# A change to a kernel

A Trainium2 kernel in raw Bass. Each change is traced through the code before it is run; then its result is given, and at the end why.

## The inputs

From the reference program:

~~~python
D_MODEL = 2048
BATCH = 1
SEQ = 256
DEPTH = 1
MIX_WIDTH = D_MODEL
POOL_WIDTH = MIX_WIDTH // 2
POOL_WINDOWS = (2, 4, 8, 16)
POOL_GROUP = POOL_WIDTH // len(POOL_WINDOWS)
ATTN_WIDTH = MIX_WIDTH - POOL_WIDTH
HEAD_DIM = 128
N_HEADS = ATTN_WIDTH // HEAD_DIM
DILATED_PATTERNS = ((128, 1), (512, 4), (2048, 16))
MAX_WINDOW = max(w for w, _ in DILATED_PATTERNS)
Q_BLOCK = 128
IN_WIDTH = POOL_WIDTH + 3 * ATTN_WIDTH
D_FF = 4 * D_MODEL
NORM_EPS = 1e-6
N_MEM = 256
D_MIX = D_MODEL
D_DELTA = D_MIX // 2
D_CONV = D_MIX - D_DELTA
DN_HEADS = 8
DN_HEAD_DIM = D_DELTA // DN_HEADS
DN_CONV_W = 4
DN_CHUNK = 64
CF_CONV_W = 31
XA_HEADS = 4
XA_HEAD_DIM = D_MODEL // XA_HEADS
D_FF_2 = 4 * D_MODEL
EPS = 1e-6
D_IN = 4 * D_DELTA + 2 * DN_HEADS + 2 * D_CONV
_drawn_inputs = setup_inputs
def setup_inputs(seed=0):
    out = dict(first_inputs(seed))
    for name, value in second_inputs(seed + 1).items():
        if name != "x":
            out[name + "_2"] = value
    return out
def setup_inputs(seed=0):
    import zlib
    import numpy as np
    out = dict(_drawn_inputs(seed))
    spreads = {}
    factors = {'norm_mix_g_2': 3.596,
     'dn_norm_g_2': 8.0,
     'cf_dw_b_2': 3.221,
     'cf_ln_g_2': 20.3,
     'cf_ln_b_2': 23.556,
     'norm_xa_g_2': 8.0,
     'norm_mem_g_2': 8.0,
     'norm_mlp_g_2': 12.62,
     'norm_final_g_2': 22.649}
    for name, (base, spread) in spreads.items():
        noise = np.random.default_rng([zlib.crc32(name.encode()), seed]).standard_normal(out[name].shape)
        drawn = base * np.exp(spread * noise) if base else spread * noise
        out[name] = __import__('jax').numpy.asarray(drawn.astype(out[name].dtype))
    for name, factor in factors.items():
        out[name] = (out[name] * factor).astype(out[name].dtype)
    return out
~~~

## The kernel

This version passes the check below. Parts that the changes do not touch are left out, as marked.

~~~python
from contextlib import ExitStack
import numpy as np
import concourse.bass as bass
from concourse import mybir
F32 = mybir.dt.float32
F32R = mybir.dt.float32r
ACT = mybir.ActivationFunctionType
ALU = mybir.AluOpType
AX_X = mybir.AxisListType.X
P = 128
T = 256
TT = T // P
# ... lines 13 to 18 left out
COLS = 1024
BANK = 512
STEP = 2
# ... lines 22 to 24 left out
SIDE = 32
HEADS = 8
HD = 128
CHUNK = 64
# ... lines 29 to 34 left out
XHD = D // XHEADS
# ... lines 36 to 38 left out
LEVELS = 6
# ... lines 40 to 42 left out
    same = (i[:, None] // CHUNK) == (i[None, :] // CHUNK)
# ... lines 44 to 68 left out
class Own:
    def __init__(self, eng, sem):
        self.eng, self.sem, self.n = eng, sem, 0
    def mark(self, ins):
        self.n += 1
        ins.then_inc(self.sem, 1)
    def wait(self):
        self.eng.wait_ge(self.sem, self.n)
def build(nc, x, mem, vectors, squares, alibi, pool_avg, w_in, pool_w, pool_scale, w_out, w_up, w_down,
          final_g, w_in2, a_log, dt_bias, w_out2, wq, wk, wv, wo, w1, w2, final_g2, out):
    ctx = ExitStack()
    with ctx:
# ... lines 81 to 85 left out
        def at(name, shape, where, dtype=F32):
# ... lines 87 to 93 left out
        SQ = at("squares", [P, 11, P], 112)
# ... lines 95 to 103 left out
        IDENT, TRI, SAME, NEGMASK, ONES = (SQ[:, n, :] for n in range(5))
# ... lines 105 to 170 left out
        LT = units_at("lower_t", 5)
        ATT = units_at("attn_t", 4)
        XT = units_at("inverse_t", 3)
        PAIRS = HEADS
        XP = at("inverse", [P, PAIRS, P], slot(0))
        XM = at("inverse_half", [P, PAIRS, P], slot(0) + 4)
        WL = at("level_product", [P, PAIRS, P], slot(7))
        XN = at("inverse_half_t", [P, PAIRS, P], slot(7) + 4)
        OFF_DIAGONAL = at("level_masks", [P, LEVELS - 2, P], slot(10) + 4)
# ... lines 180 to 224 left out
        ps = ctx.enter_context(nc.psum_tensor("ps", [P, 8, BANK], F32))
# ... lines 226 to 330 left out
        w_done = sem("w_done")
        wl_ready = sem("wl_ready")
        xw_done = sem("xw_done")
        inv_done = sem("inv_done")
        inv_a = sem("inv_a")
# ... lines 336 to 445 left out
        def move(eng, name, tokens, landed, before):
# ... lines 447 to 458 left out
            for i in tokens:
                for g in range(P // SIDE):
                    if name in ("bq", "bv"):
                        eng.dma_start(rs[g * SIDE:(g + 1) * SIDE, i].rearrange("p t h c -> p (t h c)"),
                                      rt[i * SIDE:(i + 1) * SIDE, g].rearrange("p t h c -> p (t h c)")).then_inc(landed, 16)
                    else:
                        eng.dma_start(rs[g * SIDE:(g + 1) * SIDE, :, i].rearrange("p t m r -> p t (m r)"),
                                      rt[i * SIDE:(i + 1) * SIDE, :, g * T:(g + 1) * T]).then_inc(landed, 16)
# ... lines 467 to 483 left out
            k = CONV * QK_TILES + n * HEADS + c
            return VEC[:, 1, k:k + 1]
        def dw_tap(j, c):
            k = j * HEADS + c
# ... lines 488 to 493 stand in the diff
            sp.dma_start(SQ[:, 0, :], squares[:, 0, :]).then_inc(gains_landed, 16)
            sp.dma_start(VEC_RAW[:, 0, :], vectors[0]).then_inc(gains_landed, 16)
            def load(s, src):
                if s >= NRAW:
# ... lines 498 to 504 left out
            def load_x(n, first, end):
                cols = slice(first * P, end * P)
                sp.dma_start(X[:, :, cols], x.rearrange("(t p) d -> p t d", p=P)[:, :, cols]).then_inc(x_landed[n], 16)
            def load_mlp(m, s0, p_m, h, up, down):
                rows = down.rearrange("(h s j p) n -> h s p j n", h=2, j=STEP, p=P)
                for half in range(2):
# ... lines 511 to 519 left out
                    for d in range(2):
                        for k in range(HK // STEP):
                            load(h0 + 4 * PS + d * (HK // STEP) + k, rows[half, k, :, :, d * COLS:(d + 1) * COLS])
# ... lines 523 to 552 left out
            sp.dma_start(OFF_DIAGONAL[:], squares[:, 11:, :]).then_inc(sq_landed, 16)
# ... lines 554 to 575 left out
        def _(pool):
# ... lines 577 to 585 left out
            def root(n, width, power=None, times=None):
                cols = slice(TT * n, TT * n + TT)
                power = halves[:, 0:TT] if power is None else power
                pool.wait_ge(sq_done, TT * (n + 1))
                own.mark(pool.tensor_scalar(ms[:, cols], ss[:, cols], 1.0 / width, EPS, ALU.mult, ALU.add))
                own.wait()
                pool.wait_ge(halves_ready, 2)
                last = pool.tensor_tensor(rstd[:, cols], ms[:, cols], power, ALU.pow)
                if times is not None:
                    own.mark(last)
                    own.wait()
                    last = pool.tensor_tensor(rstd[:, cols], rstd[:, cols], rstd[:, TT * times:TT * times + TT], ALU.mult)
# ... lines 598 to 666 left out
            for t in range(TT):
                col = slice(TT * N_F2 + t, TT * N_F2 + t + 1)
                part = ss_part[:, t:t + 1]
# ... lines 670 to 678 left out
        def _(pe):
            def gains_turn():
                pe.wait_ge(gains_landed, 32)
                pe.transpose(ps[:, 0, 0:P], VEC_RAW[:, 0, :], IDENT).then_inc(vec_turned, 1)
# ... lines 683 to 835 left out
            def turn_rows(src, group, done):
                for c in range(HEADS):
                    for t in range(TT):
                        last = pe.transpose(ps[:, 4 * group + c // 2, (c % 2) * T + t * P:(c % 2) * T + (t + 1) * P], src(c, t), IDENT)
# ... lines 840 to 845 left out
            def turn_probs(h):
# ... lines 847 to 850 left out
                pe.transpose(ps[:, 2 + s, 0:P], S1[:, s, 0:P], IDENT)
                pe.transpose(ps[:, 2 + s, P:T], S1[:, s, P:T], IDENT)
                pe.transpose(ps[:, 2 + s, T:NS], S1[:, s, T:NS], IDENT).then_inc(probs_turned, 1)
# ... lines 854 to 904 left out
            gemm_pass(S_OUT, P_OUT, during_out_a, H_OUT)
            gemm_pass(S_OUT + PS, P_OUT + 1)
            mlp(0, S_MLP, P_MLP, H_MLP)
            def turn_back(src, group, done):
                for t in range(TT):
# ... lines 910 to 918 stand in the diff
                    stationary(H_IN2)
                    pe.wait_ge(ba_split, 2)
                    for f in range(KT):
                        if f:
                            pe.matmul(ps[0:NBA, 4, 0:T], BAW[:, f, 0:NBA], HLO[:, f, :], start=False, stop=False)
# ... lines 924 to 927 left out
                elif (k, j) == (PS - 1, 0):
                    pe.wait_ge(ba_columns, 1)
                    for t in range(TT):
                        last = pe.transpose(ps[:, 5, 2 * t * NBA:2 * (t + 1) * NBA], BAT[0:2 * NBA, t * P:(t + 1) * P], IDENT[0:2 * NBA, 0:2 * NBA])
# ... lines 932 to 945 left out
            def during_v(k, j):
                if (k, j) == (2, 0):
                    left(P_IN2 + 1)
                    pe.transpose(ps[0:U16, 4, 0:P], gcs[:].rearrange("p t h -> p (t h)"), IDENT).then_inc(rows_ready, 1)
            def during_z(k, j):
                if (k, j) == (1, 0):
                    left(P_IN2 + 2)
                    pe.wait_ge(silu_ready, 2)
                    turn_back(COUT, 0, conv_back)
            def during_ga(k, j):
# ... lines 956 to 962 stand in the diff
                if k == 2:
                    left(P_IN2 + 3)
                    pe.wait_ge(qn_ready, 1)
                    turn_rows(lambda h, t: QTOK[:, t, h * HD:(h + 1) * HD], 1, qk2_turned)
                elif k == 3:
# ... lines 968 to 982 left out
                        t, h = u // HEADS, u % HEADS
                        last = pe.matmul(ps[:, 4 + u // 4, (u % 4) * P:(u % 4 + 1) * P],
                                         KT2[:, h, t * P:(t + 1) * P], with_[:, h, t * P:(t + 1) * P], start=True, stop=True)
                    last.then_inc(gram_done, 1)
            def during_gb(k, j):
# ... lines 988 to 1003 stand in the diff
                if k == 4:
                    pe.wait_ge(ht_lo, KT * (H_MEM + 1))
                    pe.wait_ge(v_ready, 1)
                    for u in range(U16):
                        t, h = u // HEADS, u % HEADS
                        last = pe.matmul(ps[:, 4 + u // 4, (u % 4) * P:(u % 4 + 1) * P], XT[:, u, :], VTOK[:, t, h * HD:(h + 1) * HD], start=True, stop=True)
                    last.then_inc(uw_done, 1)
                elif k == 5:
                    pe.wait_ge(uw_ready, 1)
                    pe.wait_ge(kbg_ready, 1)
                    for h in range(HEADS):
                        for t in range(TT):
                            last = pe.matmul(ps[:, 4 + h // 2, (h % 2) * T + t * P:(h % 2) * T + (t + 1) * P],
                                             KBG[:, t, h, :], XT[:, t * HEADS + h, :], start=True, stop=True)
                    last.then_inc(uw_done, 1)
            def during_wk1(k, j):
# ... lines 1020 to 1023 left out
                rows = slice(r, r + CHUNK)
                if k == 0:
                    return
                if k % 2 == 0:
# ... lines 1028 to 1031 left out
                    other = slice(CHUNK - r, P - r)
                    for h in range(HEADS):
                        tokens = slice(t * P + r, t * P + r + CHUNK)
                        pe.matmul(ps[rows, 4 + h // 4, (h % 4) * P:(h % 4 + 1) * P], WT[:, h, tokens], ST[:, h, :], start=True, stop=True)
                        last = pe.matmul(ps[other, 6 + h // 4, (h % 4) * P:(h % 4 + 1) * P], QT2[:, h, tokens], ST[:, h, :], start=True, stop=True)
                    last.then_inc(ws_done, 1)
                else:
# ... lines 1039 to 1044 left out
                    if n + 1 < T // CHUNK:
                        for h in range(HEADS):
                            last = pe.matmul(ps[:, 4 + h // 4, (h % 4) * P:(h % 4 + 1) * P], KTOK[rows, t, h * HD:(h + 1) * HD], U[rows, t, h, :], start=True, stop=True)
# ... lines 1048 to 1087 left out
            pe.wait_ge(inv_a, 2)
# ... lines 1089 to 1162 left out
        def _(act):
            own = Own(act, act_own)
            def split_next(s):
# ... lines 1166 to 1171 left out
                act.activation(WHI[:, s % NSPLIT], RAW[:, s % NRAW], ACT.Copy).then_inc(hi_ready, 1)
# ... lines 1173 to 1177 left out
            def split_tiles(h, g, first, end, group):
                for k in range(first, end):
                    act.wait_ge(turned, TURNED[h] + k // 2 + 1)
                    v = ps[:, 4 * group + (k % 8) // 2, (k % 2) * T:(k % 2 + 1) * T]
                    if g is None:
                        act.activation(HHI[:, k, :], v, ACT.Copy).then_inc(ht_hi, 1)
                    else:
                        act.activation(HHI[:, k, :], v, ACT.Copy, scale=gain(g(k))).then_inc(ht_hi, 1)
            def split_blocks(h, g0, half):
                wait_landed(act, (h, half))
                for m in range(KT // 2):
                    k = KT // 2 * half + m
                    act.activation(HHI[:, k, :].rearrange("p (j r) -> p j r", r=SIDE),
                                   blocks_of((h, half))[1][:, :, :, m, :].rearrange("p t i r -> p (t i) r"), ACT.Copy, scale=gain(g0 + k)).then_inc(ht_hi, 1)
            def left(s_end, p, t, dst, func=ACT.Copy, norm=None):
# ... lines 1193 to 1197 left out
                scale = 1.0
                if norm is not None:
                    act.wait_ge(rstd_ready, norm + 1)
                    scale = rstd_of(norm, t)
                act.activation(dst, ps[:, g:g + 2, :].rearrange("p b n -> p (b n)"), func, scale=scale).then_inc((out0, out1)[t], 1)
# ... lines 1203 to 1205 left out
            def mlp(m, s_m, p_m, norm, h, g_of):
                for half in range(2):
                    s0, p0, q0 = s_m + half * HALF_STEPS, p_m + half * HALF_PASSES, 8 * m + 4 * half
                    def hidden_hi(p):
                        act.wait_ge(hidden_squared, q0 + p + 1)
                        for t in range(TT):
                            act.activation(AHI[:, 8 * p:8 * p + 8, t * P:(t + 1) * P].rearrange("p m (i r) -> p m i r", r=SIDE),
                                           RS[:, t].rearrange("p i m r -> p m i r"), ACT.Copy).then_inc(at_hi, 1)
# ... lines 1214 to 1235 left out
            def turned_probs(h):
# ... lines 1237 to 1240 left out
                act.activation(PT1[:, s, :], ps[:, 2 + s, 0:NS], ACT.Copy).then_inc(pt_ready, 1)
# ... lines 1242 to 1247 left out
            act.activation(WHI[:, 0, 0], RAW[:, 0, 0], ACT.Copy).then_inc(first_hi, 1)
            act.wait_ge(raw_landed[0], 16)
            act.activation(WHI[:, 0, 1], RAW[:, 0, 1], ACT.Copy).then_inc(hi_ready, 1)
            split_tiles(H_IN, lambda k: G_IN + k, STEP, 2 * STEP, 1)
            for n in range(4):
                for k in range(PS):
# ... lines 1254 to 1264 left out
                    elif n in (1, 2) and k == 5:
                        wait_landed(act, ("aq", "ak")[n - 1])
                        act.activation((QT, KTT)[n - 1][:].rearrange("p h (j r) -> p h j r", r=SIDE),
                                       RS_U[:].rearrange("p t i m r -> p m (t i) r"), ACT.Copy).then_inc((qt_ready, kt_ready)[n - 1], 1)
# ... lines 1269 to 1283 left out
            for n in range(2):
                for k in range(PS):
                    if n > 0 or k >= AHEAD:
                        split_next(S_OUT + n * PS + k)
                    if (n, k) == (0, 2):
                        act.wait_ge(pooled, 1)
                        act.activation(DT[:].rearrange("p h t -> p (h t)"), ps[:, 4:8, :].rearrange("p b n -> p (b n)"), ACT.Copy).then_inc(pooled_ready, 1)
# ... lines 1291 to 1302 left out
            act.activation(BAW[:, :, 0:NBA], BARAW[:], ACT.Copy).then_inc(ba_split, 1)
            flat_low = ps[:, 0:4, :].rearrange("p b n -> p (b n)")
            flat_high = ps[:, 4:8, :].rearrange("p b n -> p (b n)")
            def conv_load(n):
# ... lines 1307 to 1310 left out
                act.activation(CIN[:, :, CONV - 1:].rearrange("p c (j r) -> p c j r", r=SIDE), RS[:].rearrange("p t i m r -> p m (t i) r"), ACT.Copy).then_inc(cin_ready, 1)
# ... lines 1312 to 1314 left out
            def back_store(n, dst):
                wait_landed(act, ("bq", None, "bv")[n])
                act.activation(dst[:, 0, :].rearrange("p (h i c) -> p h i c", h=HEADS, c=SIDE),
                               (RS_BQ, None, RS_BV)[n][:, :, 0].rearrange("p i h c -> p h i c"), ACT.Copy).then_inc(sec0, 1)
            def conv_store(dst, group):
                act.wait_ge(conv_back, 1)
                act.activation(dst[:, 0, :], ps[:, 4 * group:4 * group + 2, :].rearrange("p b n -> p (b n)"), ACT.Copy).then_inc(sec0, 1)
# ... lines 1322 to 1337 left out
            for k in range(PS):
# ... lines 1339 to 1341 left out
                elif k == 1:
# ... lines 1343 to 1347 left out
                    act.activation(sp_e[:], sp_e[:], ACT.Exp, scale=-1.0).then_inc(spe_ready, 1)
                elif k == 3:
                    conv_load(0)
                elif k == 5:
                    act.wait_ge(gate_summed, 1)
                    act.activation(egl[:].rearrange("p (t b) h -> p b t h", b=2), ps[:, 0:2, 32:48].rearrange("p b (t h) -> p b t h", h=HEADS), ACT.Exp)
                    act.activation(gcs[:].rearrange("p t h -> p (t h)"), ps[:, 0, 0:U16], ACT.Copy).then_inc(gcs_ready, 1)
# ... lines 1355 to 1361 left out
            for k in range(PS):
# ... lines 1363 to 1367 left out
                elif k in (4, 5):
                    if k == 4:
                        act.wait_ge(rows_ready, 1)
                        act.activation(GROWS[0:U16, :], ps[0:U16, 4, 0:P], ACT.Copy).then_inc(diag_ready, 1)
# ... lines 1372 to 1390 left out
            for k in range(PS):
# ... lines 1392 to 1395 left out
                if k in (2, 3, 4):
                    act.wait_ge(qk2_turned, k - 1)
                    dst = (QT2, KT2, KBT)[k - 2]
                    act.activation(dst[:].rearrange("p h t -> p (h t)"), flat_high, ACT.Copy).then_inc(qk2_ready, 1)
# ... lines 1400 to 1403 left out
                    act.activation(DEC[:], DEC[:], ACT.Exp).then_inc(decay_ready, 1)
            for k in range(PS):
                split_next(S_IN2 + 5 * PS + k)
                if k == 0:
                    left(S_IN2 + 5 * PS, P_IN2 + 4, 0, GA[:, 0, :], norm=N_IN2)
# ... lines 1409 to 1421 stand in the diff
                if k == 0:
                    left(S_KV, P_IN2 + 5, 0, GBT[:, 0, :], ACT.Sigmoid, N_IN2)
                    split_turned(H_MEM, lambda k: G_MEM + k, 0, 1)
                    left(S_KV, P_IN2 + 5, 1, GBT[:, 1, :], ACT.Sigmoid, N_IN2)
                elif k == 2:
                    split_turned(H_MEM, lambda k: G_MEM + k, 1, 1)
                elif k == 3:
                    wait_landed(act, "gl")
                    act.wait_ge(pad31_ready, 1)
                    act.activation(CIN31[:, :, DW - 1:].rearrange("p c (j r) -> p c j r", r=SIDE), RS_U[:].rearrange("p t i m r -> p m (t i) r"), ACT.Copy).then_inc(c31_in, 1)
                    act.wait_ge(c31_in, 1)
                    act.wait_ge(bke_ready, 1)
                    for t in range(TT):
                        for h in range(HEADS):
                            last = act.activation(KBG[:, t, h, :], KTOK[:, t, h * HD:(h + 1) * HD], ACT.Copy, scale=bke[:, t, h:h + 1])
                    last.then_inc(kbg_ready, 1)
                elif k == 4:
                    act.wait_ge(uw_done, 1)
                    act.activation(U[:].rearrange("p t h d -> p (t h d)"), flat_high, ACT.Copy).then_inc(uw_ready, 1)
                elif k == 5:
                    act.wait_ge(uw_done, 2)
                    act.activation(WT[:].rearrange("p h t -> p (h t)"), flat_high, ACT.Copy).then_inc(uw_ready, 1)
                elif k == 6:
                    act.wait_ge(kbg_ready, 1)
                    act.wait_ge(exps_ready, 1)
                    for t in range(TT):
                        for h in range(HEADS):
                            v = KTOK[:, t, h * HD:(h + 1) * HD]
                            last = act.activation(v, v, ACT.Copy, scale=kd[:, t, h:h + 1])
                    last.then_inc(kdec_ready, 1)
            for k in range(PS):
# ... lines 1453 to 1456 left out
                if k == 1:
                    act.wait_ge(state_done, 1)
                    act.activation(ST[:], ps[:, 4:6, :].rearrange("p b (h d) -> p (b h) d", d=HD), ACT.Copy).then_inc(state_ready, 1)
                elif k == 3:
                    act.wait_ge(attn_done, 1)
                    act.activation(O[0:CHUNK, 0], ps[0:CHUNK, 6:8, :].rearrange("p b (h d) -> p (b h) d", d=HD), ACT.Copy).then_inc(qs_ready, 1)
                elif k % 2 == 0 and k:
                    n = k // 2
                    t, rows = n // 2, slice(CHUNK * (n % 2), CHUNK * (n % 2) + CHUNK)
                    other = slice(CHUNK - rows.start, P - rows.start)
                    act.wait_ge(ws_done, n)
                    act.activation(O[rows, t], ps[other, 6:8, :].rearrange("p b (h d) -> p (b h) d", d=HD), ACT.Copy).then_inc(qs_ready, 1)
            for k in range(PS):
# ... lines 1470 to 1482 left out
                if k in (5, 6):
                    t = k - 5
                    for h in range(HEADS):
                        u = t * HEADS + h
                        last = act.activation(O[:, t, h, :], O[:, t, h, :], ACT.Copy, scale=orst[:, u:u + 1])
# ... lines 1488 to 1495 left out
            for k in range(PS):
# ... lines 1497 to 1503 left out
                elif k in (3, 4):
                    act.wait_ge(c_final, k - 2)
                    for c in range(4 * k - 12, 4 * k - 8):
                        act.activation(CS[:, c, :], COUT31[:, c, :], ACT.Silu, scale=dw_vec(1, c), bias=dw_vec(2, c)).then_inc(cs_ready, 1)
                        act.wait_ge(cs_ready, c + 1)
                        act.activation(HHI[:, HEADS + c, :], CS[:, c, :], ACT.Copy).then_inc(ht_hi, 1)
            for k in range(PS):
                split_next(S_OUT2 + PS + k)
                if k in (1, 3):
                    n = (k - 1) // 2
                    wait_landed(act, ("xk0", "xk1")[n])
                    act.activation(KXT[:, 8 * n:8 * n + 8, :].rearrange("p h (j r) -> p h j r", r=SIDE),
                                   (RS_XQ, RS_U)[n][:].rearrange("p t i m r -> p m (t i) r"), ACT.Copy).then_inc(kx_ready, 1)
                elif k == 6:
                    split_blocks(H_XQ, G_XQ, 0)
            def xprobs_of(h, b0):
# ... lines 1520 to 1523 left out
                for q in range(TT):
                    last = act.activation(PX[:, s, q, :], ps[:, b0 + s, q * T:(q + 1) * T], ACT.Exp, bias=nmax[:, s, q:q + 1],
                                          scale=float(XHD) ** -0.5, accum_out=den[:, h, q:q + 1])
                last.then_inc(xprobs, 1)
            def xturned_probs(h, b0):
# ... lines 1529 to 1532 left out
                act.activation(PXT[:, s].rearrange("p k t -> p (k t)"), ps[:, b0 + 2 + s, :], ACT.Copy).then_inc(xpt, 1)
            for n in range(2):
                for k in range(PS):
# ... lines 1536 to 1543 left out
                    elif (n, k) == (1, 2):
                        act.wait_ge(kx_turned, 1)
                        act.activation(QXT[:, 0:8, :].rearrange("p k t -> p (k t)"), flat_high, ACT.Copy).then_inc(kx_ready, 1)
# ... lines 1547 to 1556 left out
            act.activation(QXT[:, 8:16, :].rearrange("p k t -> p (k t)"), flat_low, ACT.Copy).then_inc(kx_ready, 1)
# ... lines 1558 to 1577 left out
            def scale_early(t, c):
# ... lines 1579 to 1581 left out
                act.activation(v, v, ACT.Copy, scale=rstd_of(N_F2, t)).then_inc(early_final, 1)
# ... lines 1583 to 1593 left out
        def _(dve):
            own = Own(dve, dve_own)
            def split_next(s):
# ... lines 1597 to 1600 left out
                dve.tensor_tensor(WLO[:, s % NRAW], RAW[:, s % NRAW], WHI[:, s % NSPLIT].bitcast(F32), ALU.subtract).then_inc(lo_ready, 1)
            def split_turned(h, g, half, group):
                split_tiles(h, g, KT // 2 * half, KT // 2 * (half + 1), group)
            def split_tiles(h, g, first, end, group):
                for k in range(first, end):
                    dve.wait_ge(ht_hi, KT * h + k // 2 * 2 + 2)
                    v = ps[:, 4 * group + (k % 8) // 2, (k % 2) * T:(k % 2 + 1) * T]
                    if g is None:
                        dve.tensor_tensor(HLO[:, k, :], v, HHI[:, k, :].bitcast(F32), ALU.subtract).then_inc(ht_lo, 1)
                    else:
                        dve.scalar_tensor_tensor(HLO[:, k, :], v, gain(g(k)), HHI[:, k, :].bitcast(F32), ALU.mult, ALU.subtract).then_inc(ht_lo, 1)
            def turn(name, rows, p):
                if name in RT_AFTER:
                    wait_landed(dve, RT_AFTER[name])
                for t, o in enumerate((out0, out1)):
                    dve.wait_ge(o, p + 1)
                    dve.transpose(blocks_of(name)[0][:, t, :].rearrange("p (g m r) -> p g m r", g=P // SIDE, r=SIDE),
                                  rows[:, t, :].rearrange("p (m g r) -> p g m r", g=P // SIDE, r=SIDE)).then_inc(blocks_turned, 1)
            def turn_residual(h, half):
                turn((h, half), X[:, :, COLS * half:COLS * (half + 1)], X_PASS[h] + half)
            def turn_conv(name, n):
# ... lines 1622 to 1624 left out
                for t in range(TT):
                    dve.transpose(blocks_of(name)[0][:, :, t],
                                  COUT[:, :, t * P:(t + 1) * P].rearrange("p h (j r) -> p j h r", r=SIDE)).then_inc(blocks_turned, 1)
            def split_blocks(h, g0, half):
                for m in range(KT // 2):
                    k = KT // 2 * half + m
                    dve.wait_ge(ht_hi, KT * h + k // 2 * 2 + 2)
                    dve.scalar_tensor_tensor(HLO[:, k, :].rearrange("p (j r) -> p j r", r=SIDE),
                                             blocks_of((h, half))[1][:, :, :, m, :].rearrange("p t i r -> p (t i) r"), gain(g0 + k),
                                             HHI[:, k, :].bitcast(F32).rearrange("p (j r) -> p j r", r=SIDE),
                                             ALU.mult, ALU.subtract).then_inc(ht_lo, 1)
# ... lines 1636 to 1643 left out
            def add_residual(s_end, p, c0):
                for t, o in enumerate((out0, out1)):
# ... lines 1646 to 1651 left out
                    dve.tensor_tensor(v, ps[:, g:g + 2, :].rearrange("p b n -> p (b n)"), v, ALU.add).then_inc(o, 1)
# ... lines 1653 to 1655 left out
            def add_scaled(s_end, p, c0, norm):
                dve.wait_ge(rstd_ready, norm + 1)
                for t, o in enumerate((out0, out1)):
# ... lines 1659 to 1664 left out
                    dve.scalar_tensor_tensor(v, ps[:, g:g + 2, :].rearrange("p b n -> p (b n)"), rstd_of(norm, t), v, ALU.mult, ALU.add).then_inc(o, 1)
# ... lines 1666 to 1668 left out
            def mlp(m, s_m, p_m, norm, h, g_of):
                for half in range(2):
                    s0, p0, q0 = s_m + half * HALF_STEPS, p_m + half * HALF_PASSES, 8 * m + 4 * half
                    def turned_blocks(p):
                        g = 4 * GROUPS[p0 + p]
                        wait_landed(dve, RT_AFTER["m", q0 + p])
                        for t, o in enumerate((out0, out1)):
# ... lines 1676 to 1680 left out
                            dve.transpose(RT[:, t, :].rearrange("p (g m r) -> p g m r", g=P // SIDE, r=SIDE),
                                          columns.rearrange("p (m g r) -> p g m r", g=P // SIDE, r=SIDE)).then_inc(o, 1)
# ... lines 1683 to 1686 left out
                    def hidden_lo(p):
                        for t in range(TT):
                            dve.wait_ge(at_hi, TT * (q0 + p) + t + 1)
                            tiles = slice(8 * p, 8 * p + 8), slice(t * P, (t + 1) * P)
                            dve.tensor_tensor(ALO[:, tiles[0], tiles[1]].rearrange("p m (i r) -> p m i r", r=SIDE),
                                              RS[:, t].rearrange("p i m r -> p m i r"),
                                              AHI[:, tiles[0], tiles[1]].bitcast(F32).rearrange("p m (i r) -> p m i r", r=SIDE), ALU.subtract).then_inc(at_lo, 1)
# ... lines 1694 to 1756 left out
            dve.tensor_tensor(WLO[:, 0, 0], RAW[:, 0, 0], WHI[:, 0, 0].bitcast(F32), ALU.subtract).then_inc(first_lo, 1)
            dve.wait_ge(hi_ready, 1)
            dve.tensor_tensor(WLO[:, 0, 1], RAW[:, 0, 1], WHI[:, 0, 1].bitcast(F32), ALU.subtract).then_inc(lo_ready, 1)
# ... lines 1760 to 1814 left out
            dve.tensor_tensor(BAW[:, :, NBA:], BARAW[:], BAW[:, :, 0:NBA].bitcast(F32), ALU.subtract).then_inc(ba_split, 1)
            low = ps[:, 0:4, :].rearrange("p b n -> p (b n)")
            high = ps[:, 4:8, :].rearrange("p b n -> p (b n)")
            def conv4_tap(n, j):
# ... lines 1819 to 1824 left out
                for c in range(HEADS):
# ... lines 1826 to 1828 left out
                    else:
                        if c == 0:
                            own.wait()
                        last = dve.scalar_tensor_tensor(COUT[:, c, :], src, weight, COUT[:, c, :], ALU.mult, ALU.add)
                    if j < CONV - 1:
                        own.mark(last)
                if j == CONV - 1:
                    last.then_inc(conv_done, 1)
            def conv31_taps(first, end):
                for j in range(first, end):
                    for c in range(HEADS):
                        src = CIN31[:, c, j:j + T]
                        if j == 0:
                            last = dve.tensor_scalar(COUT31[:, c, :], src, dw_tap(j, c), dw_vec(0, c), ALU.mult, ALU.add)
                        else:
                            if c == 0:
                                dve.wait_ge(c31_own, HEADS * j)
                            last = dve.scalar_tensor_tensor(COUT31[:, c, :], src, dw_tap(j, c), COUT31[:, c, :], ALU.mult, ALU.add)
# ... lines 1847 to 1849 left out
            def back_store(n, dst):
                wait_landed(dve, ("bq", None, "bv")[n])
                dve.tensor_copy(dst[:, 1, :].rearrange("p (h i c) -> p h i c", h=HEADS, c=SIDE),
# ... lines 1853 to 1862 left out
            def sum_squares(n):
                dve.wait_ge(l2_sq, n + 1)
                dve.tensor_reduce(l2[:, n, :], SQT[:].rearrange("p t h d -> p (t h) d"), AX_X, ALU.add).then_inc(l2_sum, 1)
            def softplus_gate():
                dve.wait_ge(spe_ready, 1)
                own.mark(dve.tensor_scalar(sp_z[:], sp_e[:], 2.0, None, ALU.add))
                own.wait()
                own.mark(dve.reciprocal(sp_z[:], sp_z[:]))
                own.wait()
                own.mark(dve.tensor_tensor(sp_z[:], sp_z[:], sp_e[:], ALU.mult))
                own.wait()
                own.mark(dve.tensor_tensor(sp_q[:], sp_z[:], sp_z[:], ALU.mult))
                own.wait()
                own.mark(dve.tensor_scalar(sp_p[:], sp_q[:], 1.0 / (2 * LOG_TERMS - 1), None, ALU.mult))
                for n in range(LOG_TERMS - 2, 0, -1):
                    own.wait()
                    own.mark(dve.scalar_tensor_tensor(sp_p[:], sp_p[:], 1.0 / (2 * n + 1), sp_q[:], ALU.add, ALU.mult))
                own.wait()
                own.mark(dve.scalar_tensor_tensor(sp_p[:], sp_p[:], 1.0, sp_z[:], ALU.add, ALU.mult))
                own.mark(dve.tensor_scalar(adt[:], adt[:], 0.0, None, ALU.max))
                own.wait()
                own.mark(dve.scalar_tensor_tensor(sp_p[:], sp_p[:], 2.0, adt[:], ALU.mult, ALU.add))
                own.wait()
# ... lines 1886 to 1893 stand in the diff
                return units.rearrange("p u c -> p (u c)")
            def halves_of(lv):
                return each_pair(SQ[:, 5 + lv, :])
            high_units = ps[:, 4:8, :].rearrange("p b (u c) -> p (b u) c", c=P)
            for k in range(AHEAD, PS):
# ... lines 1899 to 1908 left out
                elif k == 7:
                    dve.wait_ge(ba_turned, 1)
                    dve.wait_ge(rstd_ready, N_IN2 + 1)
                    for t in range(TT):
                        own.mark(dve.tensor_scalar(ba[:, t, :], ps[:, 5, (2 * t + 1) * NBA:2 * (t + 1) * NBA], rstd_of(N_IN2, t), None, ALU.mult))
                    own.wait()
                    for t in range(TT):
                        last = dve.scalar_tensor_tensor(ba[:, t, :], ps[:, 5, 2 * t * NBA:(2 * t + 1) * NBA], rstd_of(N_IN2, t), ba[:, t, :], ALU.mult, ALU.add)
                    last.then_inc(ba_out, 1)
            for k in range(PS):
                split_next(S_IN2 + PS + k)
                if k == 0:
# ... lines 1921 to 1923 left out
                    own.mark(dve.tensor_tensor(adt[:], ba[:, :, HEADS:NBA], dtb[:].unsqueeze(1).broadcast_to([P, TT, HEADS]), ALU.add))
# ... lines 1925 to 1929 left out
                elif 3 <= k < 3 + CONV:
                    if k == 6:
                        dve.wait_ge(gcs_ready, 1)
                        dve.tensor_tensor(kd[:].rearrange("p t h -> p (t h)"), ps[:, 0, 16:16 + U16], gcs[:].rearrange("p t h -> p (t h)"), ALU.subtract).then_inc(kd_sub, 1)
# ... lines 1934 to 1965 left out
            for k in range(PS):
# ... lines 1967 to 1978 left out
                elif k == 4:
                    dve.wait_ge(gates_landed, 64)
                    own.mark(dve.tensor_tensor(DEC[:], DEC[:], gcs[:].rearrange("p t h -> p (t h)").unsqueeze(2).broadcast_to([P, U16, P]), ALU.subtract))
                elif k == 5:
# ... lines 1983 to 1986 left out
                    dve.tensor_tensor(DEC[:], DEC[:], NEGMASK.unsqueeze(1).broadcast_to([P, U16, P]), ALU.add).then_inc(decsub_ready, 1)
                elif k in (6, 7):
                    dve.wait_ge(gram_done, k - 5)
                    dve.wait_ge(decay_ready, 1)
                    dst = LT if k == 6 else ATT
                    dve.tensor_tensor(dst[:].rearrange("p u c -> p (u c)"), high, DEC[:].rearrange("p u c -> p (u c)"), ALU.mult).then_inc(gram_ready, 1)
# ... lines 1993 to 1999 stand in the diff
                xpt = XT[:, 0:PAIRS, :]
                if k == 0:
                    left(S_IN2 + 5 * PS, P_IN2 + 4, GA[:, 1, :], N_IN2)
                    own.wait()
                    own.mark(dve.tensor_tensor(xpt, eye, WL[:], ALU.subtract))
                elif k == 1:
                    own.wait()
                    dve.tensor_tensor(XM[:], XP[:], halves_of(1), ALU.mult).then_inc(xm_ready, 1)
                elif k <= LEVELS:
                    if k > 2:
                        own.mark(dve.transpose(flat(xpt), flat(XP[:])))
                        own.wait()
                        dve.tensor_tensor(XN[:], xpt, halves_of(k - 1), ALU.mult).then_inc(xn_ready, 1)
# ... lines 2013 to 2019 stand in the diff
                        own.mark(dve.tensor_tensor(XT[:, PAIRS:, :], XP[:], each_pair(TRI), ALU.mult))
                split_next(S_IN2 + 5 * PS + k)
                if k == 0:
                    own.wait()
                    own.mark(dve.transpose(flat(XP[:]), flat(xpt)))
                elif k == 1:
# ... lines 2026 to 2032 stand in the diff
                    dve.wait_ge(inv_done, 1)
# ... lines 2034 to 2040 stand in the diff
            for k in range(PS):
                split_next(S_KV + k)
                if k == 0:
                    split_turned(H_MEM, lambda k: G_MEM + k, 0, 1)
                    dve.wait_ge(out0, P_IN2 + 6)
# ... lines 2046 to 2056 left out
            for k in range(PS):
# ... lines 2058 to 2060 left out
                rows = slice(r, r + CHUNK)
                if k == 0:
                    dve.wait_ge(uw_ready, 1)
                elif k % 2 == 0:
                    dve.wait_ge(ws_done, n)
                    dve.tensor_tensor(U[rows, t], U[rows, t], two(4)[rows], ALU.subtract).then_inc(vn_ready, 1)
                else:
                    if 1 <= n < T // CHUNK - 1:
                        dve.wait_ge(state_done, n + 1)
                        dve.wait_ge(sd_ready, n)
                        dve.tensor_tensor(ST[:], SD[:], two(4), ALU.add).then_inc(state_ready, 1)
                    if r:
                        seen = slice(CHUNK if t == 0 else 0, P)
                        dve.wait_ge(qs_ready, (1, 4)[t])
                        own.mark(dve.tensor_tensor(O[seen, t], O[seen, t], eg[seen, t, :].unsqueeze(2).broadcast_to([seen.stop - seen.start, HEADS, HD]), ALU.mult))
                        own.wait()
                        dve.wait_ge(attn_done, t + 1)
                        dve.tensor_tensor(O[seen, t], O[seen, t], two(6)[seen], ALU.add).then_inc(o_ready, 1)
# ... lines 2079 to 2091 left out
            for k in range(PS):
# ... lines 2093 to 2101 left out
                elif k == 1:
                    dve.wait_ge(c_summed, 1)
                    for n in range(2):
                        v = COUT31[:, 4 * n:4 * n + 4, :]
                        dve.scalar_tensor_tensor(v, ps[:, 0, 0:T].unsqueeze(1).broadcast_to([P, 4, T]), -1.0 / COLS, v,
                                                 ALU.mult, ALU.add).then_inc(c_centred, 1)
                elif k == 2:
                    dve.wait_ge(c_sq_summed, 1)
                    dve.tensor_scalar(LN_VAR[:], ps[:, 1:3, 0], 1.0 / COLS, EPS, ALU.mult, ALU.add).then_inc(c_var, 1)
                    dve.wait_ge(c_rstd, 1)
                    for t in range(TT):
                        last = dve.tensor_scalar(LN_DIAG[:, t, :], IDENT, LN_RSTD[:, t:t + 1], None, ALU.mult)
# ... lines 2114 to 2118 left out
                elif k in (3, 4):
                    for c in range(4 * k - 12, 4 * k - 8):
                        dve.wait_ge(ht_hi, KT * H_OUT2 + HEADS + c + 1)
                        dve.tensor_tensor(HLO[:, HEADS + c, :], CS[:, c, :], HHI[:, HEADS + c, :].bitcast(F32), ALU.subtract).then_inc(ht_lo, 1)
# ... lines 2123 to 2132 left out
            def xmaxima(h, b0):
# ... lines 2134 to 2137 left out
                own.mark(dve.tensor_reduce(nmax[:, s, :], ps[:, b0 + s, :].rearrange("p (q k) -> p q k", q=TT), AX_X, ALU.max))
# ... lines 2139 to 2186 left out
            def add_last(t, c):
                dve.wait_ge(last_done, 2 * t + c + 1)
                v = X[:, t, COLS + c * BANK:COLS + (c + 1) * BANK]
                dve.scalar_tensor_tensor(v, ps[:, 4 * GROUPS[-1] + 2 * t + c, :], rstd_of(N_MLP2, t), v, ALU.mult, ALU.add).then_inc(last_added, 1)
            def gain_last(t, c):
                dve.wait_ge(last_added, 2 * t + c + 1)
                cols = slice(COLS + c * BANK, COLS + (c + 1) * BANK)
                dve.tensor_tensor(LAST[:, t, c * BANK:(c + 1) * BANK], X[:, t, cols], GB[:, cols], ALU.mult).then_inc(gained, 1)
# ... lines 2195 to 2209 left out
def kernel(**inputs):
# ... lines 2211 to 2215 left out
    def rows(*names):
# ... lines 2217 to 2244 left out
~~~

## The check

Each version is built for the chip and then run in the instruction-level simulator with its race detector on. The run must end, and the outputs must be finite and agree with the reference within bounds. A version can fail by a data race, a semaphore race, a deadlock, NaN or inf, wrong values, a read of memory that it has not written, or a refusal by the build. The simulator fills memory that was never written with NaN and refuses most reads of bytes that still belong to an earlier tile.

## Change 1, to the kernel above

~~~diff
--- before.py
+++ after.py
@@ -488,6 +488,9 @@
             return VEC[:, 2 + k // 124, k % 124:k % 124 + 1]
         def blocks(w):
             return w.rearrange("(s j p) n -> s p j n", j=STEP, p=P)
+        def by_bank(units):
+            return units.rearrange("p (b u) c -> p b u c", u=2)
+        w_units, xw_units = (ps[:, 4:8, 2 * P * n:2 * P * (n + 1)].rearrange("p b (u c) -> p b u c", c=P) for n in range(2))
         block = ctx.enter_context(nc.Block())
         @block.sync
         def _(sp):
@@ -910,9 +913,13 @@
                     for c in range(HEADS):
                         last = pe.transpose(ps[:, 4 * group + 2 * t + c // 4, (c % 4) * P:(c % 4 + 1) * P], src[:, c, t * P:(t + 1) * P], IDENT)
                 last.then_inc(done, 1)
-            def pairs(lhs, rhs, bank):
-                for h in range(PAIRS):
-                    last = pe.matmul(ps[:, bank + h // 4, (h % 4) * P:(h % 4 + 1) * P], lhs[:, h, :], rhs[:, h, :], start=True, stop=True)
+            def pairs(lhs, rhs, part, groups=range(P // SIDE), out=0, left_of=0, right_of=0):
+                for n in range(PAIRS):
+                    for g in groups:
+                        h = (n + 2 * g) % PAIRS
+                        own, of_out, of_left, of_right = (slice(b * SIDE, (b + 1) * SIDE) for b in (g, g ^ out, g ^ left_of, g ^ right_of))
+                        c = 2 * P * part + h % 2 * P + of_right.start
+                        last = pe.matmul(ps[of_out, 4 + h // 2, c:c + SIDE], lhs[own, h, of_left], rhs[own, h, of_right], start=True, stop=True)
                 return last
             def during_q(k, j):
                 if (k, j) == (PS - 2, 0):
@@ -956,7 +963,7 @@
                 if (k, j) == (7, 1):
                     pe.wait_ge(gram_ready, 2)
                     for h in range(HEADS):
-                        last = pe.transpose(ps[:, 4 + h // 4, (h % 4) * P:(h % 4 + 1) * P], LT[:, HEADS + h, :], IDENT)
+                        last = pe.transpose(ps[:, 4 + h // 2, (h % 2) * P:(h % 2 + 1) * P], LT[:, HEADS + h, :], IDENT)
                     last.then_inc(lp_turned, 1)
                 if j:
                     return
@@ -988,16 +995,17 @@
                 if 2 <= k <= LEVELS:
                     if j == 0:
                         pe.wait_ge(xm_ready, k - 1)
-                        pairs(LT, XM, 4).then_inc(w_done, 1)
+                        across = int(k == LEVELS)
+                        pairs(LT, XM, 0, out=across, left_of=across).then_inc(w_done, 1)
                     elif k < LEVELS:
                         pe.wait_ge(wl_ready, k - 1)
                         pe.wait_ge(xn_ready, k - 1)
-                        pairs(XN, WL, 6).then_inc(xw_done, 1)
+                        pairs(XN, WL, 1).then_inc(xw_done, 1)
                     else:
                         pe.wait_ge(inv_a, 1)
                         pe.wait_ge(xn_ready, k - 1)
-                        pairs(WL, XN, 4)
-                        pairs(XN, WL, 6).then_inc(inv_done, 1)
+                        pairs(WL, XN, 0, groups=(1, 3), out=1, left_of=1)
+                        pairs(XN, WL, 1, groups=(0, 2), right_of=1).then_inc(inv_done, 1)
             def during_wk0(k, j):
                 if j:
                     return
@@ -1409,13 +1417,12 @@
                 elif k == LEVELS:
                     act.wait_ge(w_done, k - 1)
                     act.wait_ge(xw_done, k - 2)
-                    act.activation(WL[:], ps[:, 4:6, :].rearrange("p b (u c) -> p (b u) c", c=P), ACT.Copy).then_inc(inv_a, 1)
+                    act.activation(by_bank(WL[:]), w_units, ACT.Copy).then_inc(inv_a, 1)
                     act.wait_ge(inv_done, 1)
                     act.wait_ge(inv_b, 1)
                     for r in (0, CHUNK):
                         rows, cols = slice(r, r + SIDE), slice(r + SIDE, r + CHUNK)
-                        last = act.activation(XT[rows, 0:PAIRS, cols], ps[rows, 4:6, :].rearrange("p b (u c) -> p (b u) c", c=P)[:, :, cols],
-                                              ACT.Copy, scale=-1.0)
+                        last = act.activation(by_bank(XT[rows, 0:PAIRS, cols]), w_units[rows, :, :, cols], ACT.Copy, scale=-1.0)
                     last.then_inc(inv_a, 1)
             for k in range(PS):
                 split_next(S_KV + k)
@@ -1886,8 +1893,6 @@
                 dve.wait_ge(ea_ready, 1)
                 dve.scalar_tensor_tensor(gate[:], sp_p[:], -1.0, alog[:].unsqueeze(1).broadcast_to([P, TT, HEADS]), ALU.mult, ALU.mult).then_inc(gate_ready, 1)
             eye = IDENT.unsqueeze(1).broadcast_to([P, PAIRS, P])
-            w_units = ps[:, 4:6, :].rearrange("p b (u c) -> p (b u) c", c=P)
-            xw_units = ps[:, 6:8, :].rearrange("p b (u c) -> p (b u) c", c=P)
             def each_pair(m):
                 return m.unsqueeze(1).broadcast_to([P, PAIRS, P])
             def flat(units):
@@ -1993,7 +1998,7 @@
                     if k == 7:
                         dve.wait_ge(lp_turned, 1)
                         dve.wait_ge(gram_ready, 1)
-                        own.mark(dve.tensor_tensor(LT[:, 0:PAIRS, :], LT[:, 0:PAIRS, :], w_units, ALU.add))
+                        own.mark(dve.tensor_tensor(by_bank(LT[:, 0:PAIRS, :]), by_bank(LT[:, 0:PAIRS, :]), w_units, ALU.add))
                         own.wait()
                         own.mark(dve.tensor_tensor(WL[:], LT[:, 0:PAIRS, :], each_pair(SQ[:, 5, :]), ALU.mult))
             for k in range(PS):
@@ -2013,7 +2018,7 @@
                     if k < LEVELS:
                         dve.wait_ge(w_done, k - 1)
                         dve.wait_ge(sq_landed, 32)
-                        dve.tensor_tensor(WL[:], w_units, each_pair(OFF_DIAGONAL[:, k - 2, :]), ALU.mult).then_inc(wl_ready, 1)
+                        dve.tensor_tensor(by_bank(WL[:]), w_units, by_bank(each_pair(OFF_DIAGONAL[:, k - 2, :])), ALU.mult).then_inc(wl_ready, 1)
                     else:
                         dve.wait_ge(xn_ready, k - 1)
                         dve.tensor_tensor(xpt, xpt, each_pair(TRI), ALU.mult).then_inc(inv_b, 1)
@@ -2026,7 +2031,7 @@
                     dve.tensor_tensor(XN[:], xpt, halves_of(1), ALU.mult).then_inc(xn_ready, 1)
                 elif k < LEVELS:
                     dve.wait_ge(xw_done, k - 1)
-                    own.mark(dve.tensor_tensor(XP[:], XP[:], xw_units, ALU.subtract))
+                    own.mark(dve.tensor_tensor(by_bank(XP[:]), by_bank(XP[:]), xw_units, ALU.subtract))
                     own.wait()
                     dve.tensor_tensor(XM[:], XP[:], halves_of(k), ALU.mult).then_inc(xm_ready, 1)
                 elif k == LEVELS:
@@ -2034,7 +2039,7 @@
                     own.wait()
                     for r in (0, CHUNK):
                         rows, cols = slice(r, r + SIDE), slice(r + SIDE, r + CHUNK)
-                        last = dve.tensor_scalar(XT[rows, PAIRS:, cols], xw_units[rows, :, cols], -1.0, None, ALU.mult)
+                        last = dve.tensor_scalar(by_bank(XT[rows, PAIRS:, cols]), xw_units[rows, :, :, cols], -1.0, None, ALU.mult)
                     last.then_inc(inv_b, 1)
                 else:
                     dve.tensor_tensor(heads(VTOK), heads(VTOK), per_head(beta[:]), ALU.mult).then_inc(v_ready, 1)
~~~

### Trace

1. Hunks in order.
- 488: adds `by_bank`, and `w_units` and `xw_units` as columns 0:256 and 256:512 of each of banks 4 to 7. Unit h sits in bank 4 + h//2.
- 910: `pairs` now issues 32x32x32 matmuls per partition block g, into bank 4 + h//2, with XORed blocks.
- 956: the `lp_turned` transposes go to bank 4 + h//2, columns (h%2)*128.
- 988: the calls in `during_gb` use part 0 or 1 with `across`, `groups`, `out`, `left_of` and `right_of`. Waits and increments stay as they were (`w_done`, `xw_done`, `inv_done`).
- 1409: ACT copies `w_units` to `WL`, then reads `w_units[rows, :, :, cols]` into `XT`.
- 1886: the old views, banks 4:6 and 6:8, are removed.
- 1993, 2013, 2026: the DVE add to `LT`, the masked `WL` product and the subtraction from `XP` use the new views.
- 2034: DVE reads `xw_units[rows, :, :, cols]` into `XT[rows, PAIRS:, cols]`.

2. Layout of the turned halves. Transposes for h = 0, 1, 2, 7 land at bank 4 cols 0:128, bank 4 cols 128:256, bank 5 cols 0:128 and bank 7 cols 128:256. `w_units` is bank b, columns 0:256, with u = h%2, so `by_bank(LT[:, 0:PAIRS, :])` pairs unit 2b+u with the same cell. The PE waits on `gram_ready` 2, after DVE has read both grams from banks 4 to 7, so nobody is reading them. DVE waits on `lp_turned`. This agrees.

3. `pairs` with the defaults. n = 0 gives g = 0..3 with h = 0, 2, 4, 6, in banks 4, 5, 6, 7. n = 3 gives h = 3, 5, 7, 1, in banks 5, 6, 7, 4. n = 7 gives h = 7, 1, 3, 5, in banks 7, 4, 5, 6. Each h meets each g once. Output partitions are block g and columns are block g: `lhs[own, h, of_left]` has 32 columns, matching 32 output partitions. K is 32 and operand starts are 0, 32, 64 and 96, which the tensor-engine page of the Trainium skill allows for tiles. `start=True` clears bits only, and nothing accumulates here, so earlier neighbours in the bank keep their data.

4. Are diagonal blocks enough for k = 2..5? These levels merge blocks of 2, 4, 8 and 16 into 4, 8, 16 and 32, all inside a 32-block. Every k < LEVELS call reads only block (g, g) of both operands. The off-diagonal 32-blocks of `w_units` hold the transposed `LT`, and the mask `OFF_DIAGONAL` removes them if it is confined to its level; its definition is left out.

5. The subtraction `by_bank(XP[:]) ... xw_units` also covers off-diagonal 32-blocks never written by `pairs`. They hold earlier gram results, which filled all of banks 4 to 7, so they are written and finite. They enter `XP`, and through the blockwise transpose `xpt`. Can they reach a matmul? `XM` and `XN` are read at (g, g) only. At the end `xpt` and `XP` are multiplied by `TRI`, and the block at rows r:r+32, columns r+32:r+64 is overwritten by ACT and by DVE. Everything else off the diagonal depends on `TRI`, whose lines are left out. No fault is visible.

6. Last level, k = 6. W: `LT[own, h, g^1]` with `XM[own, h, g]` gives output block (g^1, g), so all four crossing blocks are written. ACT copies all of `w_units`. Then `pairs(WL, XN, 0, groups=(1, 3), out=1, left_of=1)`: g = 1 reads `WL` block (1, 0), which is written, and outputs rows 0:32, columns 32:64. g = 3 gives rows 64:96, columns 96:128. `pairs(XN, WL, 1, groups=(0, 2), right_of=1)`: g = 0 reads `WL` block (0, 1) and outputs rows 0:32, columns 32:64. These are exactly the windows that ACT and DVE read for r = 0 and r = 64. The values are right.

7. Two row tiles in one bank and quadrant? The first call ends at n = 7 with g = 1, h = 1 (bank 4, quadrant 0) and g = 3, h = 5 (bank 6, quadrant 2). The second begins with g = 0, h = 0: bank 4, quadrant 0, from row tile 0 right behind row tile 1. The PSUM page of the Trainium skill reports that writes from different row tiles into one bank and quadrant can collide. Nothing but queue order stands between them, so this is a possible conflict.

8. PE against DVE in the shared banks, k = 2. PE writes part 0 and increments `w_done`; DVE waits on `w_done`, reads and increments `wl_ready`; PE waits on `wl_ready` 1 before writing part 1; DVE waits on `xw_done` 1, reads, and `own.wait()` precedes the `XM` product that increments `xm_ready` to 2; PE at k = 3 waits on `xm_ready` 2. At k = 5 the same chain gives `xm_ready` 5, which k = 6 requires. PE and DVE alternate strictly, although w and xw now share banks.

9. ACT against PE at k = 6. ACT waits on `w_done` 5 and `xw_done` 4, copies and increments `inv_a` to 1. PE waits on `inv_a` 1 before writing. DVE's last read of `xw_units` preceded `xm_ready` 5, hence W and `w_done` 5. Ordered.

10. ACT against DVE after `inv_done`. ACT: `act.wait_ge(inv_done, 1)`, `act.wait_ge(inv_b, 1)`, then two activations reading `w_units[rows, :, :, cols]` with rows 0:32, then 64:96. DVE: `dve.wait_ge(inv_done, 1)`, `own.wait()`, then two `tensor_scalar` reading `xw_units[rows, :, :, cols]` with the same rows. What orders one behind the other? The first `inv_b` increment is the earlier `TRI` multiply of `xpt`, before DVE's reads. The second comes after them, but ACT asks only for 1. DVE does not wait on `inv_a` here. Both are released by the same `inv_done`.

11. Which banks? ACT reads columns 32:64 and 96:128 of each part-0 unit in banks 4, 5, 6 and 7; DVE reads the part-1 columns of banks 4, 5, 6 and 7; both use quadrants 0 and 2. Earlier ACT had banks 4:6 and DVE 6:8, which were disjoint. The PSUM page of the Trainium skill says two different engines on one bank and quadrant collide even for reads against reads at disjoint columns. Elsewhere the code keeps this rule: DVE's `split_tiles` waits for `k // 2 * 2 + 2`, until ACT has left both tiles of the bank. Here no such wait exists.

12. Weighing. Step 10 with step 11 is an unordered pair on the same banks and quadrants, released by one semaphore, so it is present on every schedule as an absent order and likely overlaps in time. Step 7 is a weaker conflict of the same kind, slightly earlier. Values, shapes and counts close, and no deadlock appears since no wait changed. The forecast is a PSUM bank conflict between ACT and DVE after `inv_done`.

Verdict before the run: it fails with a data race (chance of passing: 8 in 100).

### Result

The version failed with a data race.

~~~text
PsumBankConflict: PSUM bank conflict (core 0): PE WRITE(ps) and the earlier PE WRITE(ps) both use PSUM bank 4, partitions 0-31, and nothing orders them: the earlier instruction is PE instruction #5958 and engine PE is only synchronized with PE instructions through #5931. PSUM collision: two Tensor Engine matmuls from different row tiles (stationary operands at SBUF partitions 32 and 0, tiling mode 32x32) write the same PSUM bank quadrant (partitions 0-31 and 0-31) without ordering. The PE array runs different row tiles of one tiling mode concurrently; on trn2 this is NRT error 1004 (PSUM_COLLISION) at 4 or more fp32 columns per matmul and silently wrong sums at 1-2 columns.
Prior Instruction I-8513 :  PE Matmult out=[dt.float32@ps_set+2208:[[4096, 32], [1, 32]]] in=[dt.float32@inverse_half_t_124_set+32928:[[1024, 32], [1, 32]], dt.float32@level_product_123_set+32896:[[1024, 32], [1, 32]]] start_tensor_calc=True stop_tensor_calc=True tile_size=(32, 32) tile_position=(32, 0) 
Current Instruction I-8515 :  PE Matmult out=[dt.float32@ps_set+2336:[[4096, 32], [1, 32]]] in=[dt.float32@level_product_123_set+32:[[1024, 32], [1, 32]], dt.float32@inverse_half_t_124_set:[[1024, 32], [1, 32]]] start_tensor_calc=True stop_tensor_calc=True tile_size=(32, 32) tile_position=(0, 0) 
~~~

## Trying a fix

Step 7 found it: prior output +2208 is bank 4, `h` = 1, row tile 32; current +2336 is bank 4, `h` = 0, row tile 0. Disjoint bank pairs for the two last products separate both PE writes and the unordered ACT and DVE reads of steps 10 and 11.

~~~diff
--- before.py
+++ after.py
@@ -914,11 +914,12 @@
                         last = pe.transpose(ps[:, 4 * group + 2 * t + c // 4, (c % 4) * P:(c % 4 + 1) * P], src[:, c, t * P:(t + 1) * P], IDENT)
                 last.then_inc(done, 1)
-            def pairs(lhs, rhs, part, groups=range(P // SIDE), out=0, left_of=0, right_of=0):
+            def pairs(lhs, rhs, part, groups=range(P // SIDE), out=0, left_of=0, right_of=0, apart=False):
                 for n in range(PAIRS):
                     for g in groups:
                         h = (n + 2 * g) % PAIRS
                         own, of_out, of_left, of_right = (slice(b * SIDE, (b + 1) * SIDE) for b in (g, g ^ out, g ^ left_of, g ^ right_of))
-                        c = 2 * P * part + h % 2 * P + of_right.start
-                        last = pe.matmul(ps[of_out, 4 + h // 2, c:c + SIDE], lhs[own, h, of_left], rhs[own, h, of_right], start=True, stop=True)
+                        bank, unit = (4 + 2 * part + h // 4, h % 4) if apart else (4 + h // 2, 2 * part + h % 2)
+                        c = unit * P + of_right.start
+                        last = pe.matmul(ps[of_out, bank, c:c + SIDE], lhs[own, h, of_left], rhs[own, h, of_right], start=True, stop=True)
                 return last
             def during_q(k, j):
@@ -1005,6 +1006,6 @@
                         pe.wait_ge(inv_a, 1)
                         pe.wait_ge(xn_ready, k - 1)
-                        pairs(WL, XN, 0, groups=(1, 3), out=1, left_of=1)
-                        pairs(XN, WL, 1, groups=(0, 2), right_of=1).then_inc(inv_done, 1)
+                        pairs(WL, XN, 0, groups=(1, 3), out=1, left_of=1, apart=True)
+                        pairs(XN, WL, 1, groups=(0, 2), right_of=1, apart=True).then_inc(inv_done, 1)
             def during_wk0(k, j):
                 if j:
@@ -1423,5 +1424,6 @@
                     for r in (0, CHUNK):
                         rows, cols = slice(r, r + SIDE), slice(r + SIDE, r + CHUNK)
-                        last = act.activation(by_bank(XT[rows, 0:PAIRS, cols]), w_units[rows, :, :, cols], ACT.Copy, scale=-1.0)
+                        last = act.activation(XT[rows, 0:PAIRS, cols], ps[rows, 4:6, :].rearrange("p b (u c) -> p (b u) c", c=P)[:, :, cols],
+                                              ACT.Copy, scale=-1.0)
                     last.then_inc(inv_a, 1)
             for k in range(PS):
@@ -2040,5 +2042,5 @@
                     for r in (0, CHUNK):
                         rows, cols = slice(r, r + SIDE), slice(r + SIDE, r + CHUNK)
-                        last = dve.tensor_scalar(by_bank(XT[rows, PAIRS:, cols]), xw_units[rows, :, :, cols], -1.0, None, ALU.mult)
+                        last = dve.tensor_scalar(XT[rows, PAIRS:, cols], ps[rows, 6:8, :].rearrange("p b (u c) -> p (b u) c", c=P)[:, :, cols], -1.0, None, ALU.mult)
                     last.then_inc(inv_b, 1)
                 else:
~~~

The last products now write banks 4:6 and 6:8, so row tiles 32 and 0, and 96 and 64, never share a bank there, and ACT and DVE read separate banks. The wait on `inv_a` orders both behind the earlier W product and its copy. The risks are a wrong cell index and stale off-diagonal blocks meeting a left-out mask. The indices match the read views, and `TRI` likely stays within chunks, so a pass is likely. Chance of passing: 86 in 100.

The patched version passed the check.

The run confirms that separate banks let the last two products pass with no wait added, a cure of the fault; the patched version was not run on a chip. It gives up the four-bank spread only for those products and their two reads. The ACT and DVE half was never reported or tested alone, so the run does not prove it was needed. The forecast's "`TRI` likely stays within chunks" guesses at left-out lines.

## Why change 1 failed

The deciding rule stands in the message and on the PSUM page of the Trainium skill: different row tiles of one tiling mode must not write one bank quadrant unordered. Before the change, whole 128-row matmuls and separate banks (`pairs(WL, XN, 4)`, `pairs(XN, WL, 6)`) protected this place.

A chip would probably be harmed too: the page measured error 1004 from 4 fp32 columns per matmul, and these write 32 (this kernel on a chip: not run).

The trace in hindsight. Step 7 decided it: it names the reported pair, with the right bank, quadrant and row tiles. The final step then put another pair first.

- Step 12, "The forecast is a PSUM bank conflict between ACT and DVE": the first conflict was PE against PE, in bank 4.
- Step 12, "weaker conflict": it was the one reported.

The missing order between the ACT and DVE reads of steps 10 and 11 follows from the printed code, and the skill's bank rule makes it a conflict, but the run stopped at the PE pair and did not report it. In the patched version those reads use separate banks, ACT 4 and 5 and DVE 6 and 7. Steps 4 and 5 leaned on left-out mask definitions.

To carry over. When full-height matmuls are split into 32-row tiles with shifted output blocks, list for each bank and quadrant which row tile writes it, across consecutive calls as well as within one; queue order does not separate different row tiles of one tiling mode there. When two results start sharing banks, also check the two engines that read them after one common semaphore.
